# A change to a kernel

A Trainium2 kernel in raw Bass. Each change is traced through the code before it is run; then its result is given, and at the end why.

## The inputs

From the reference program:

~~~python
D_MODEL = 1024
BATCH = 1
SEQ = 1024
DEPTH = 1
DEC_BATCH = 8
DEC_SEQ = 4
PAST_LEN = 2048
PAGE_SIZE = 128
NORM_EPS = 1e-6
GDN_HEADS = 8
GDN_DK = 128
GDN_DV = 128
GDN_CONV = 4
GDN_CHUNK = 64
GDN_QK_WIDTH = GDN_HEADS * GDN_DK
GDN_WIDTH = GDN_HEADS * GDN_DV
GDN_CONV_DIM = 2 * GDN_QK_WIDTH + GDN_WIDTH
SWA_Q_HEADS = 16
SWA_KV_HEADS = 4
SWA_HEAD_DIM = 64
SWA_GROUP = SWA_Q_HEADS // SWA_KV_HEADS
SWA_WIDTH = SWA_Q_HEADS * SWA_HEAD_DIM
SWA_KV_WIDTH = SWA_KV_HEADS * SWA_HEAD_DIM
WINDOW = 128
IN_SIZES = (GDN_QK_WIDTH, GDN_QK_WIDTH, GDN_WIDTH, GDN_WIDTH, GDN_HEADS, GDN_HEADS, SWA_WIDTH, SWA_KV_WIDTH, SWA_KV_WIDTH, D_MODEL, D_MODEL)
IN_DIM = sum(IN_SIZES)
N_GROUPS = 4
EXPERTS_PER_GROUP = 8
N_EXPERTS = N_GROUPS * EXPERTS_PER_GROUP
TOP_K = 2
EXPERT_FF = 512
MOE_BLOCK = 128
kernel_name = 'hybrid_gdn_swa_sink_hmoe_step'
~~~

The reference program's inputs, by name, type and shape:

~~~text
x_prompt: float32 [1, 1024, 1024]
x_sample: float32 [8, 4, 1024]
state_gdn: float32 [1, 8, 8, 128, 128]
state_conv: float32 [1, 8, 3, 3072]
cache_k_win: float32 [1, 8, 128, 4, 64]
cache_v_win: float32 [1, 8, 128, 4, 64]
c_prompt: float32 [1, 1024]
c_sample: float32 [8, 1024]
w_ada: float32 [1, 1024, 6144]
b_ada: float32 [1, 6144]
g_mix_pre: float32 [1, 1024]
g_mix_post: float32 [1, 1024]
g_ffn_pre: float32 [1, 1024]
g_ffn_post: float32 [1, 1024]
w_in: float32 [1, 1024, 7696]
conv_w: float32 [1, 4, 3072]
a_log: float32 [1, 8]
dt_bias: float32 [1, 8]
gdn_norm: float32 [1, 128]
sinks: float32 [1, 16]
w_br_gdn: float32 [1, 1024, 1024]
w_br_swa: float32 [1, 1024, 1024]
w_out: float32 [1, 1024, 1024]
w_group: float32 [1, 1024, 4]
b_group: float32 [1, 4]
w_router: float32 [1, 1024, 32]
b_router: float32 [1, 32]
w_gate: float32 [1, 32, 1024, 512]
w_up: float32 [1, 32, 1024, 512]
w_down: float32 [1, 32, 512, 1024]
~~~

## The kernel

This version passes the check below. Parts that the changes do not touch are left out, as marked.

~~~python
from contextlib import ExitStack
import concourse.bass as bass
from concourse import mybir
ACT = mybir.ActivationFunctionType
ALU = mybir.AluOpType
AX_X = mybir.AxisListType.X
F32 = mybir.dt.float32
F32R = mybir.dt.float32r
I32 = mybir.dt.int32
U32 = mybir.dt.uint32
P = 128
D = 1024
KD = D // P
T = 1024
NB, TS = 8, 4
NS = NB * TS
NT = T // P
TA = T + NS
# ... lines 19 to 21 left out
GQ = QH // KVH
WIN = 128
NG, EG = 4, 8
NE = NG * EG
# ... lines 26 to 35 left out
NOV = (2 * TA - NE) // P
NSLOT = (NE + NOV) * P
# ... lines 38 to 47 left out
    def sb(self, name, shape, dt=F32):
        return self.ctx.enter_context(self.nc.sbuf_tensor(name, shape, dt))
# ... lines 50 to 55 left out
    def sem(self, name):
        return self.ctx.enter_context(self.nc.semaphore(name))
def constants(nc, c, pool):
# ... lines 59 to 95 left out
    for n, step in enumerate(steps):
        step().then_inc(c.made, 1)
        pool.wait_ge(c.made, n + 1)
# ... lines 99 to 105 left out
def front(nc, c, x_prompt, x_sample, c_prompt, c_sample, w_ada, b_ada, g_pre, w_in, a_log, dt_bias, conv_w, state_conv):
    R = 1 + NB
# ... lines 108 to 111 left out
    A = NT + 1
# ... lines 113 to 117 left out
    with ExitStack() as ctx:
# ... lines 119 to 139 left out
        x_loaded = [k.sem(f"in_x_loaded{t}") for t in range(A)]
        zeroed, twos, tanhed, doubled, c_turned, c_copied, g_copied = (k.sem(n) for n in (
# ... lines 142 to 150 left out
        with nc.Block() as block:
            @block.sync
            def _(sp):
# ... lines 154 to 158 left out
                for t in range(A):
                    r = P if t < NT else NS
                    sp.dma_start(x[t][0:r, :], x_prompt[0, t * P:(t + 1) * P, :] if t < NT else x_sample.rearrange("b t d -> (b t) d")).then_inc(x_loaded[t], 16)
# ... lines 162 to 176 left out
            def _(act):
# ... lines 178 to 189 left out
                def root(n, lo, hi, r):
                    act.wait_ge(squared, hi)
                    nc.scalar.activation(lg[0:r, lo:hi], ss[0:r, lo:hi], ACT.Ln, scale=1.0 / D, bias=c.bias[0:r, 0:1]).then_inc(logged, 1)
                    act.wait_ge(logged, n + 1)
                    nc.scalar.activation(rs[0:r, lo:hi], lg[0:r, lo:hi], ACT.Exp, scale=-0.5).then_inc(rooted, 1)
                for t in range(A):
                    r = P if t < NT else NS
                    act.wait_ge(x_loaded[t], 16)
                    if t == 0:
                        act.wait_ge(c.made, N_CONSTANTS)
# ... lines 200 to 222 left out
                nc.scalar.activation(t3[:], t3[:], ACT.Ln, bias=c.bias[:, 3:4]).then_inc(vb, 1)
# ... lines 224 to 229 left out
            def _(dve):
                for b in range(2):
                    nc.vector.memset(B[b][:], 0.0).then_inc(zeroed, 1)
# ... lines 233 to 268 left out
                nc.vector.tensor_tensor(s4(c.hT[:, :, T:TA]), s4(smp[:]), row4(shT[:]), ALU.add).then_inc(smps, 1)
# ... lines 270 to 281 left out
                def step(ins):
                    n[0] += 1
                    ins.then_inc(vv, 1)
                    dve.wait_ge(vv, n[0])
# ... lines 286 to 309 left out
            def _(pe):
                pe.wait_ge(c.made, 2)
# ... lines 312 to 318 left out
                pe.wait_ge(zeroed, 2)
# ... lines 320 to 377 left out
def delta_prompt(nc, c, w_in, gdn_norm, out_state):
    C4 = 4 * P
    C3 = TA // 3
    with ExitStack() as ctx:
# ... lines 382 to 391 left out
        S = k.sb("gd_S", [P, P])
# ... lines 393 to 402 left out
        sem = k.sem
# ... lines 404 to 413 left out
        wt, nw, s_zero, vps, vns, sps, ss, o_sq, o_sum, o_log, o_root, o_gate, o_done, stored = (sem("gd_" + n) for n in (
# ... lines 415 to 425 left out
        with nc.Block() as block:
# ... lines 427 to 433 left out
            def _(sp):
                def load(t, j):
                    sp.dma_start(w[t][:], wsrc[:, :, bass.ds(j * P + (CQ, CK, CV, CZ)[t], P)]).then_inc(w_loaded[t], 16)
                def body(i, nxt):
# ... lines 438 to 446 left out
                    sp.dma_start(out_state[0, 0, bass.ds(i, 1)].rearrange("a k v -> (a k) v"), S[:]).then_inc(stored, 16)
# ... lines 448 to 451 left out
                sp.wait_ge(stored, 16 * H)
# ... lines 453 to 487 left out
            def _(act):
                def evac(t, u, j):
                    done, out = ((qk_proj, qk_evac), (qk_proj, qk_evac), (v_proj, v_evac), (z_proj, z_evac))[t]
                    n = (t * 3 + u, t * 3 + u, u, u)[t]
                    act.wait_ge(done, j * (6 if t < 2 else 3) + n + 1)
# ... lines 493 to 515 left out
                def body(i, nxt):
# ... lines 517 to 523 left out
                    for t in range(2):
                        for g in range(2):
                            n = i * 4 + t * 2 + g + 1
                            act.wait_ge(summed, n)
                            nc.scalar.activation(th[t][:, g * C4:(g + 1) * C4], X[g][t][:], ACT.Ln,
                                                 scale=float(DK) if t == 0 else 1.0, bias=c.bias[:, 2 - t:3 - t]).then_inc(logged, 1)
# ... lines 530 to 569 left out
                    for g in range(2):
                        act.wait_ge(o_sum, i * 2 + g + 1)
                        nc.scalar.activation(DT[g][:], X[g][1][:], ACT.Ln, scale=1.0 / DK, bias=c.bias[:, 0:1]).then_inc(o_log, 1)
# ... lines 573 to 587 left out
            def _(dve):
# ... lines 589 to 606 left out
                def body(i, nxt):
                    dve.wait_ge(stored, i * 16)
# ... lines 609 to 682 left out
            def _(pe):
                def project(t, u, half, j):
                    done = (qk_proj, qk_proj, v_proj, z_proj)[t]
# ... lines 686 to 696 left out
                    if half == 1:
                        last.then_inc(done, 1)
# ... lines 699 to 826 left out
def conv_outputs(nc, c, w_in, out_p, out_s):
    NTL = 3 * H
    R = NB * (CONV - 1)
    with ExitStack() as ctx:
# ... lines 831 to 837 left out
        packed, turned, out, stored = k.sem("co_packed"), k.sem("co_turned"), k.sem("co_out"), k.sem("co_stored")
        with nc.Block() as block:
# ... lines 840 to 858 left out
            def _(sp):
                sp.dma_start(c.wkv[:], kmajor(w_in[0])[:, :, CKB:CKB + 2 * KVH * DH]).then_inc(c.kv_loaded, 16)
                sp.wait_ge(out, 1)
                sp.dma_start(out_s[0].rearrange("b j n -> (b j) n"), rows_s[:]).then_inc(stored, 16)
                sp.dma_start(out_p[0, 0].rearrange("j (n p) -> (j n) p", p=P), rows_p[:]).then_inc(stored, 16)
                sp.wait_ge(stored, 32)
def delta_sample(nc, c, gdn_norm, state_gdn, out_state):
    HS = H * NS
    with ExitStack() as ctx:
# ... lines 868 to 881 left out
        S = [k.sb(f"ds_S{b}", [P, NB, P]) for b in range(2)]
# ... lines 883 to 893 left out
        staged, vps, vns, vms, sps, decayed, updated, stored = (k.sem("ds_" + n) for n in (
# ... lines 895 to 900 left out
        with nc.Block() as block:
            @block.sync
            def _(sp):
                sp.dma_start(gn[:], gdn_norm.rearrange("a d -> d a")).then_inc(gn_loaded, 16)
                with sp.Fori(0, H // 2) as i:
                    for b in range(2):
                        sp.wait_ge(stored, i * 32)
                        sp.dma_start(S[b][:], state_gdn[0, :, bass.ds(i * 2 + b, 1)].rearrange("s a k v -> (a k) s v")).then_inc(s_loaded[b], 16)
                    for b in range(2):
                        sp.wait_ge(updated, i * 4 + b * 2 + 2)
                        sp.dma_start(out_state[0, :, bass.ds(i * 2 + b, 1)].rearrange("s a k v -> (a k) s v"), S[b][:]).then_inc(stored, 16)
                sp.wait_ge(stored, 16 * H)
            @block.gpsimd
            def _(pool):
                n = [0]
                def step(ins):
                    n[0] += 1
                    ins.then_inc(pools, 1)
                    pool.wait_ge(pools, n[0])
# ... lines 920 to 926 left out
                with pool.Fori(0, H // 2) as i:
                    for b in range(2):
                        hh = i * 2 + b
                        pool.wait_ge(sps, i * 4)
                        nc.gpsimd.tensor_tensor(nwm[b][:], bm[:], nwT[:, bass.ds(hh * NS, NS)].unsqueeze(1).to_broadcast([P, NB, NS]), ALU.mult).then_inc(staged, 1)
# ... lines 932 to 939 left out
            def _(act):
# ... lines 941 to 951 left out
                nc.scalar.activation(sq[:, HS:2 * HS], B[0][:, HS:2 * HS], ACT.Ln, bias=c.bias[:, 1:2]).then_inc(act_s, 1)
# ... lines 953 to 965 left out
                nc.scalar.activation(r[:], B[7][:, 0:HS], ACT.Ln, scale=1.0 / DK, bias=c.bias[:, 0:1]).then_inc(act_s, 1)
# ... lines 967 to 969 left out
            def _(dve):
                n = [0]
                def step(ins):
                    n[0] += 1
                    ins.then_inc(vec, 1)
                    dve.wait_ge(vec, n[0])
# ... lines 976 to 1011 left out
                with dve.Fori(0, H // 2) as i:
                    for b in range(2):
# ... lines 1014 to 1017 left out
                        nc.vector.tensor_tensor(vnm[b][:], vn[b][:].unsqueeze(1).to_broadcast([NS, NB, P]), cm[:].unsqueeze(2).to_broadcast([NS, NB, P]), ALU.mult).then_inc(vms, 1)
# ... lines 1019 to 1085 left out
def window_tokens(nc, c, w_in, cache_k, cache_v, outs):
    KV = KVH * DH
    with ExitStack() as ctx:
# ... lines 1089 to 1092 left out
        q_loaded, mul, out, stored, old, cleared = (k.sem("wt_" + n) for n in ("q_loaded", "mul", "out", "stored", "old", "cleared"))
        N = 4
        with nc.Block() as block:
            @block.sync
            def _(sp):
# ... lines 1098 to 1101 left out
                sp.dma_start(outs[4][0, 0].rearrange("w h d -> w (h d)"), klast[:]).then_inc(stored, 16)
                sp.dma_start(outs[5][0, 0].rearrange("w h d -> w (h d)"), c.vtok[:, NT, :]).then_inc(stored, 16)
                for s in range(NB):
                    at = slice(s * TS, (s + 1) * TS)
                    sp.dma_start(outs[8][0, s, WIN - TS:WIN].rearrange("w h d -> w (h d)"), c.ks[at, 0:KV]).then_inc(stored, 16)
                    sp.dma_start(outs[9][0, s, WIN - TS:WIN].rearrange("w h d -> w (h d)"), c.ks[at, KV:2 * KV]).then_inc(stored, 16)
                sp.wait_ge(stored, 16 * (2 + 2 * NB))
# ... lines 1109 to 1138 left out
def window_prompt(nc, c, w_in, sinks):
# ... lines 1140 to 1142 left out
    with ExitStack() as ctx:
# ... lines 1144 to 1159 left out
        sk_loaded, made, staged, proj, evacs = (k.sem("wp_" + n) for n in ("sk_loaded", "made", "staged", "proj", "evac"))
# ... lines 1161 to 1168 left out
        with nc.Block() as block:
# ... lines 1170 to 1183 left out
            def _(pool):
                steps = [nc.gpsimd.memset(kT[:, 0:WIN], 0.0), nc.gpsimd.memset(mask[:], 0.0)]
                n = 0
                for ins in steps:
                    n += 1
                    ins.then_inc(made, 1)
                    pool.wait_ge(made, n)
                for ap, base, pattern, channel in ((mask[:], 0, [[0, 2], [1, W2]], -1), (mask[:], WIN, [[0, 2], [-1, W2]], 1)):
                    n += 1
                    nc.gpsimd.affine_select(out=ap, in_=ap, compare_op=ALU.is_ge, fill=NEG, base=base, pattern=pattern, channel_multiplier=channel).then_inc(made, 1)
                    pool.wait_ge(made, n)
                nc.gpsimd.memset(mask[:, 0, 0:WIN], NEG).then_inc(made, 1)
                with pool.Fori(0, KVH) as i:
                    pool.wait_ge(outs_, i * NT)
                    nc.gpsimd.tensor_copy(vh[:], c.vtok[:, :, bass.ds(i * DH, DH)]).then_inc(staged, 1)
                    for q in range(NT):
# ... lines 1200 to 1202 left out
                        nc.gpsimd.tensor_tensor(s[b][:], s[b][:], rd[b][:].unsqueeze(2).to_broadcast([P, GQ, W2]), ALU.mult).then_inc(normed, 1)
            @block.scalar
            def _(act):
# ... lines 1206 to 1209 left out
                def body(i, nxt):
# ... lines 1211 to 1214 left out
                    for q in range(NT):
# ... lines 1216 to 1218 left out
                        for g in range(GQ):
                            last = nc.scalar.activation(s[b][:, g, :], s[b][:, g, :], ACT.Exp, bias=nm[b][:, g:g + 1], accum_out=sm[b][:, g:g + 1])
# ... lines 1221 to 1234 left out
            def _(dve):
# ... lines 1236 to 1238 left out
                dve.wait_ge(made, 5)
                with dve.Fori(0, KVH) as i:
# ... lines 1241 to 1248 left out
                    for q in range(NT):
# ... lines 1250 to 1253 left out
                        for m in range(2):
                            nc.vector.scalar_tensor_tensor(s[b][:].rearrange("p (t a) k -> p a t k", a=2)[:, m], sc[b][m][:].rearrange("p (g k) -> p g k", g=2), SCALE,
                                                           mask[:, min(q, 1), :].unsqueeze(1).to_broadcast([P, 2, W2]), ALU.mult, ALU.add).then_inc(masked, 1)
# ... lines 1257 to 1275 left out
            def _(pe):
                pe.wait_ge(made, 1)
# ... lines 1278 to 1329 left out
def window_sample(nc, c, cache_k, cache_v, sinks):
# ... lines 1331 to 1334 left out
    with ExitStack() as ctx:
# ... lines 1336 to 1355 left out
        with nc.Block() as block:
# ... lines 1357 to 1365 left out
            def _(pool):
                n = [0]
                def step(ins):
                    n[0] += 1
                    ins.then_inc(pools, 1)
                    pool.wait_ge(pools, n[0])
                def select(ap, op, fill, base, pattern, channel):
                    step(nc.gpsimd.affine_select(out=ap, in_=ap, compare_op=op, fill=fill, base=base, pattern=pattern, channel_multiplier=channel))
                step(nc.gpsimd.memset(mrow[:], 1.0))
                new = mrow[:, WIN:NK]
                select(new, ALU.is_ge, 0.0, 0, [[-1, NS]], 1)
                new = new.rearrange("p (b r) -> p b r", r=TS)
                select(new, ALU.is_ge, 0.0, TS - 1, [[TS, NB], [0, TS]], -1)
# ... lines 1379 to 1384 left out
            def _(pe):
# ... lines 1386 to 1395 left out
                for b in range(2):
# ... lines 1397 to 1417 left out
                    for x in range(HB):
                        for h in range(KVH):
                            for par in range(2):
                                dst = B[0][par * DH:(par + 1) * DH, 0:2 * KVH * NS // 2].rearrange("p (n u x r) -> p n u x r", n=KVH, u=2, x=HB)[:, h, :, x, :]
                                rows = lambda ap: ap[:, h, x * 32:x * 32 + GQ * TS].rearrange("p (u a r) -> p u a r", u=2, a=2)[:, :, par, :]
                                nc.tensor.matmul(dst, vc[b][:, x, h * DH:(h + 1) * DH], rows(ptc), start=True, stop=False)
                                last = nc.tensor.matmul(dst, c.ks[:, KV + h * DH:KV + (h + 1) * DH], rows(ptn), start=False, stop=True)
                    last.then_inc(pes, 1)
            @block.scalar
            def _(act):
                for b in range(2):
                    act.wait_ge(vec, V0 + V_ * b + 10)
                    for h in range(KVH):
                        last = nc.scalar.activation(s[:, h, :], s[:, h, :], ACT.Exp, bias=nm[:, h:h + 1], accum_out=sm[:, h:h + 1])
# ... lines 1432 to 1437 left out
            def _(dve):
                n = [0]
                def step(ins):
                    n[0] += 1
                    ins.then_inc(vec, 1)
                    dve.wait_ge(vec, n[0])
# ... lines 1444 to 1453 left out
                for b in range(2):
# ... lines 1455 to 1460 left out
                    for m in range(2):
                        step(nc.vector.scalar_tensor_tensor(s[:, 2 * m:2 * m + 2, :], B[4 + m][:, 0:2 * NK].rearrange("p (h k) -> p h k", h=2), SCALE,
                                                            mask[:, b, :].unsqueeze(1).to_broadcast([P, 2, NK]), ALU.mult, ALU.add))
# ... lines 1464 to 1470 left out
                    step(nc.vector.tensor_tensor(s[:], s[:], rd[:].unsqueeze(2).to_broadcast([P, KVH, NK]), ALU.mult))
                    dve.wait_ge(pes, 1 + 4 * b + 4)
                    step(nc.vector.tensor_copy(c.obT[:, :, T + b * NS // 2:T + (b + 1) * NS // 2], B[0][:, 0:KVH * NS].rearrange("p (n x) -> p n x", n=2 * KVH)))
def merge(nc, c, w_in, w_br_gdn, w_br_swa):
    G = 3
    R = TA // G
    FT = D // P
    STEPS = G * FT
    with ExitStack() as ctx:
# ... lines 1480 to 1484 left out
        zero = k.sb("mg_zero", [P, D])
        pm = [[k.psum(f"mg_psum{b}{q}") for q in range(4)] for b in range(2)]
        w_loaded = [k.sem(f"mg_w_loaded{q}") for q in range(4)]
        stored = [k.sem(f"mg_stored{b}") for b in range(2)]
        w_high, w_low, x_round, x_low, x_high, x_high_b, mul, tanhed, halved, added, cleared, padded = (k.sem("mg_" + n) for n in (
            "w_high", "w_low", "x_rounded", "x_low", "x_high", "x_high_b", "mul", "tanhed", "halved", "added", "cleared", "padded"))
# ... lines 1491 to 1507 left out
        with nc.Block() as block:
# ... lines 1509 to 1525 left out
                        load_next(g * FT + FT - 1, 0)
            @block.gpsimd
            def _(pool):
                nc.gpsimd.memset(zero[:], 0.0).then_inc(cleared, 1)
                pool.wait_ge(cleared, 1)
                pool.dma_start(c_merged[:, :, TA:(NT + 1) * P], zero[:, 0:KD * (P - NS)].rearrange("p (k q) -> p k q", k=KD)).then_inc(padded, 16)
                pool.dma_start(c.yb[NE * P:NSLOT].rearrange("(b p) d -> p b d", p=P), zero[:].unsqueeze(1).to_broadcast([P, NOV, D])).then_inc(padded, 16)
                for g in range(G):
                    pool.wait_ge(x_low, 3 * g + 3)
                    nc.gpsimd.tensor_tensor(high_of(2, g), x_of(2, g), xl[2][:].bitcast(F32), ALU.subtract).then_inc(x_high_b, 1)
                pool.wait_ge(padded, 32)
            @block.tensor
            def _(pe):
# ... lines 1539 to 1559 left out
            def _(act):
# ... lines 1561 to 1574 left out
                def body(g, j, s, b, nxt):
# ... lines 1576 to 1588 left out
                    act.dma_start(c.merged[bass.ds(j * P, P), g * R:(g + 1) * R], out[b][:]).then_inc(stored[b], 16)
# ... lines 1590 to 1595 left out
                for b in range(2):
                    act.wait_ge(stored[b], 16 * STEPS // 2)
            @block.vector
            def _(dve):
# ... lines 1600 to 1613 left out
                def body(g, j, s, b, nxt):
# ... lines 1615 to 1628 left out
                    if g == 0 and not isinstance(j, int):
                        dve.wait_ge(stored[b], (j - b) * 8)
                    else:
                        dve.wait_ge(stored[b], (s - b) * 8)
# ... lines 1633 to 1646 left out
def out_project(nc, c, x_prompt, x_sample, w_out, g_post, g_pre, w_group, b_group, w_router, b_router):
    NL = NG + NE
    with ExitStack() as ctx:
# ... lines 1650 to 1662 left out
        r_loaded, rows, grows, g_ready, s_ready = (k.sem("op_" + n) for n in ("wr_loaded", "rows_loaded", "gains_loaded", "gate_ready", "scale_ready"))
        m_loaded, x_loaded, h_stored = ([k.sem(f"op_{n}{b}") for b in range(2)] for n in ("m_loaded", "x_loaded", "h_stored"))
        cleared, mixed, squared, logged, rooted, us, x1s, vs, h2s, turned, t_act, t_dve, routed, l_out = (k.sem("op_" + n) for n in (
            "cleared", "mixed", "squared", "logged", "rooted", "u", "x1", "v", "h2", "turned", "t_act", "t_dve", "routed", "l_out"))
# ... lines 1667 to 1669 left out
        with nc.Block() as block:
            @block.sync
            def _(sp):
                def load(t, b, r=P):
                    sp.dma_start(k3(mT[b][:]), merged[:, :, bass.ds(t * P, P)]).then_inc(m_loaded[b], 16)
                    src = x_sample.rearrange("b t d -> (b t) d") if r == NS else x_prompt[0, bass.ds(t * P, P), :]
                    sp.dma_start(x[b][0:r, :], src).then_inc(x_loaded[b], 16)
# ... lines 1677 to 1689 left out
            def _(pool):
                for n, r in enumerate((gate, scale, shift)):
                    nc.gpsimd.memset(r[:, 1, :], 0.0).then_inc(cleared, 1)
                def body(t, b, i, _):
                    pool.wait_ge(h2s, t + 1)
                    r = NS if isinstance(t, int) else P
                    pool.dma_start(c.h2[bass.ds(t * P, r), :], hb[b][0:r, :]).then_inc(h_stored[b], 16)
# ... lines 1697 to 1729 left out
            def _(act):
                act.wait_ge(cleared, 3)
                for n, r in ((2, gate), (4, scale), (3, shift)):
                    load_rows(act, r, c.mod, n, rows)
# ... lines 1734 to 1741 left out
                def norm(n, src, b, scale_bias):
                    nc.scalar.activation(junk[:], src, ACT.Square, accum_out=ss[b][:]).then_inc(squared, 1)
                    act.wait_ge(squared, n + 1)
                    nc.scalar.activation(lg[b][:], ss[b][:], ACT.Ln, scale=1.0 / D, bias=scale_bias).then_inc(logged, 1)
                    act.wait_ge(logged, n + 1)
                    nc.scalar.activation(rs[b][:], lg[b][:], ACT.Exp, scale=-0.5).then_inc(rooted, 1)
                def body(t, b, i, last_tile):
                    act.wait_ge(mixed, t + 1)
                    norm(t * 2, M[b][:], 0, c.bias[:, 1:2])
                    act.wait_ge(x1s, t + 1)
                    norm(t * 2 + 1, c.x1[:, bass.ds(t, 1), :].rearrange("p a d -> p (a d)"), 1, c.bias[:, 0:1])
# ... lines 1753 to 1756 left out
            def _(dve):
                dve.wait_ge(rows, 3 * ROWS_DMAS)
# ... lines 1759 to 1764 left out
                def body(t, b, i, m):
# ... lines 1766 to 1770 left out
                    dve.wait_ge(x_loaded[b], i * 16 + 16)
# ... lines 1772 to 1784 left out
def route(nc, c, w_gate, w_up, w_down):
    NT1 = NT + 1
    L = c.logits
    with ExitStack() as ctx:
# ... lines 1789 to 1797 left out
        thr, gts, nov = k.sb("rt_thr", [NE, MAXB - 1]), k.sb("rt_gts", [NE, MAXB - 1]), k.sb("rt_nov", [NE, 1])
        iota_e, iota_b = k.sb("rt_iota_e", [P, NE]), k.sb("rt_iota_b", [1, NOV])
        off, pos, far = k.sb("rt_off", [P, NE]), k.sb("rt_pos", [P, NT1, NE]), k.sb("rt_far", [P, NT1, NE])
        ends, cmp_, ob = k.sb("rt_ends", [1, NE]), k.sb("rt_cmp", [1, NOV, NE]), k.sb("rt_ob", [1, NOV])
# ... lines 1802 to 1813 stand in the diff
            def _(sp):
                for b in range(2):
                    for u in range(UNITS):
                        sp.dma_start(c.wl[b][u][:], expert_unit(w_gate, w_up, w_down, u, b)).then_inc(c.w_loaded[b][u], 16)
            @block.gpsimd
            def _(pool):
                nc.gpsimd.iota(iw[:], [[-1, NE]], base=NE, channel_multiplier=0, allow_small_or_imprecise_dtypes=True).then_inc(made, 1)
                nc.gpsimd.iota(iota_e[:], [[P, NE]], base=0, channel_multiplier=0, allow_small_or_imprecise_dtypes=True).then_inc(made, 1)
                nc.gpsimd.iota(iota_b[:], [[1, NOV]], base=0, channel_multiplier=0, allow_small_or_imprecise_dtypes=True).then_inc(made, 1)
# ... lines 1823 to 1829 stand in the diff
                pool.wait_ge(vec, ROUTE_STEPS)
                for t in range(NT1):
                    r = P if t < NT else NS
                    for n in range(2):
                        pool.indirect_dma_start(c.slot_tok[:], bass.IndirectOffsetOnAxis(ap=c.slot[0:r, 2 * t + n:2 * t + n + 1], axis=0),
# ... lines 1835 to 1844 left out
            def _(pe):
                pe.wait_ge(vec, 35)
                flat = lambda ap: ap.rearrange("p t e -> p (t e)")
                nc.tensor.matmul(ppos[:, 0:NT1 * NE], c.before[:], flat(both[:]), start=True, stop=False)
                nc.tensor.matmul(ppos[:, 0:NT1 * NE], c.ones[:], flat(pre[:]), start=False, stop=True).then_inc(ranked, 1)
                nc.tensor.matmul(pcnt[0:NE, 0:1], total[:], c.ones[:, 0:1], start=True, stop=True).then_inc(counted, 1)
                pe.wait_ge(vec, 37)
                nc.tensor.matmul(pov[:, 0:NE], nov[:].to_broadcast([NE, P]), c.before[0:NE, 0:NE], start=True, stop=True)
                nc.tensor.matmul(pov[:, NE:2 * NE], nov[:].to_broadcast([NE, P]), c.upper[0:NE, 0:NE], start=True, stop=True).then_inc(overs, 1)
                pe.wait_ge(vec, ROUTE_STEPS + 1)
                nc.tensor.transpose(ppos[:, 0:NSLOT // P], ids_f[:], c.ident[0:NSLOT // P, 0:NSLOT // P]).then_inc(ids_turned, 1)
            @block.vector
            def _(dve):
                v = nc.vector
                def step(ins):
                    steps[0] += 1
                    ins.then_inc(vec, 1)
                    dve.wait_ge(vec, steps[0])
                dve.wait_ge(made, MADE)
# ... lines 1864 to 1868 left out
                step(v.tensor_tensor(goh[:], goh[:], iw[:, 0:NG].unsqueeze(1).to_broadcast([P, NT1, NG]), ALU.mult))
# ... lines 1870 to 1872 left out
                step(v.tensor_tensor(E[:].rearrange("p t (g e) -> p t g e", g=NG), le.rearrange("p t (g e) -> p t g e", g=NG),
                                     goh[:].unsqueeze(3).to_broadcast([P, NT1, NG, EG]), ALU.add))
                for n, mx in ((0, m1), (1, m2)):
# ... lines 1876 to 1879 left out
                    step(v.tensor_tensor(val[:], val[:], iw[:].unsqueeze(1).to_broadcast([P, NT1, NE]), ALU.mult))
# ... lines 1881 to 1902 left out
                step(v.tensor_copy(pos[:].rearrange("p t e -> p (t e)"), ppos[:, 0:NT1 * NE]))
                step(v.tensor_scalar(far[:], pos[:], float(P), None, ALU.is_ge))
                dve.wait_ge(overs, 1)
                step(v.tensor_scalar(off[:], pov[:, 0:NE], float(NE - 1), float(P), ALU.add, ALU.mult))
                step(v.tensor_tensor(off[:], off[:], iota_e[:], ALU.subtract))
                step(v.tensor_tensor(far[:], far[:], off[:].unsqueeze(1).to_broadcast([P, NT1, NE]), ALU.mult))
                step(v.tensor_tensor(pos[:], pos[:], far[:], ALU.add))
                step(v.tensor_tensor(pos[:], pos[:], iota_e[:].unsqueeze(1).to_broadcast([P, NT1, NE]), ALU.add))
# ... lines 1911 to 1914 left out
                step(v.tensor_tensor(cmp_[:], ends[:].unsqueeze(1).to_broadcast([1, NOV, NE]), iota_b[:].unsqueeze(2).to_broadcast([1, NOV, NE]), ALU.is_le))
                step(v.tensor_reduce(ob[:], cmp_[:], AX_X, ALU.add))
                step(v.tensor_copy(c.over[:, 0:NOV], ob[:]))
                step(v.tensor_copy(c.over[:, NOV:NOV + 1], ends[:, NE - 1:NE]))
                step(v.tensor_copy(c.slot[:], slotf[:].rearrange("p t n -> p (t n)")))
                assert steps[0] == ROUTE_STEPS, steps[0]
                dve.wait_ge(ids_loaded, 16)
# ... lines 1922 to 1927 stand in the diff
        return pmajor((w_gate, w_up)[u // 2][0, bass.ds(e, 1)].rearrange("a k n -> (a k) n"))[:, 4 * (u % 2):4 * (u % 2) + 4, :]
    return pmajor(w_down[0, bass.ds(e, 1)].rearrange("a k n -> (a k) n"))[:, 2 * (u - 4):2 * (u - 3), :].rearrange("p k (c n) -> p (k c) n", c=2)
UNITS = 6
def experts(nc, c, w_gate, w_up, w_down):
    with ExitStack() as ctx:
        k = Kit(nc, ctx)
# ... lines 1934 to 1940 stand in the diff
        th, two, gu = (k.sb("ex_" + n, [P, FF]) for n in ("th", "two", "gu"))
        ah, al = (k.sb("ex_" + n, [P, FF], F32R) for n in ("ah", "al"))
        TT = [k.psum(f"ex_T{b}") for b in range(2)]
# ... lines 1944 to 1949 stand in the diff
            body(0, 0, 0, 0, True)
            with eng.Fori(0, NE // 2 - 1) as i:
                body(i * 2 + 1, 1, i, i, True)
# ... lines 1953 to 1956 left out
        def before(e, n):
            return n if is_first(e) else e * UNITS + (n - 2)
# ... lines 1959 to 1962 left out
        with nc.Block() as block:
            @block.sync
            def _(sp):
                def load(e, b, u):
                    sp.dma_start(wl[b][u][:], expert_unit(w_gate, w_up, w_down, u, e)).then_inc(w_loaded[b][u], 16)
                def ups(e, b):
                    for u in range(4):
                        sp.wait_ge(used, before(e, u + 1))
                        load(e + 2, b, u)
                def downs(e, b):
                    for h in range(2):
                        sp.wait_ge(used, before(e, 5 + h))
# ... lines 1975 to 1984 left out
            def _(pool):
                def gather(e, b):
                    if not (isinstance(e, int) and e < 2):
                        pool.wait_ge(turned, e + -1)
# ... lines 1989 to 2007 stand in the diff
                    pe.wait_ge(x_loaded[b], n * 16 + 16)
                    pe.wait_ge(t_low, e * 2)
                    for m in range(KD):
# ... lines 2011 to 2033 left out
                def downs(e, b):
                    pe.wait_ge(a_low, e + 1)
                    pe.wait_ge(y_act, e)
                    pe.wait_ge(y_dve, e)
# ... lines 2038 to 2057 left out
            def _(act):
# ... lines 2059 to 2063 left out
                def up_high(e, b, n, u):
                    high(e, b, n, u, up_slot(e, b, u), before(e, u))
                def down_high(e, b, n, h):
                    high(e, b, n, 4 + h, down_slot(b, h), e * UNITS + (8 + h) if not (isinstance(e, int) and e == NE - 1) else 6 * NE - 2 + h)
                def x_high(e):
                    act.wait_ge(turned, e + 1)
                    for m in range(2):
                        nc.scalar.activation(xh[:, m * 512:(m + 1) * 512], TT[m][:], ACT.Copy).then_inc(t_high, 1)
# ... lines 2072 to 2084 stand in the diff
                        a_split(e + -1)
                        down_high(e + -1, 1 - b, i, 0)
                    act.wait_ge(used, before(e, 2))
                    nc.scalar.activation(th[:], pg[:], ACT.Tanh, scale=0.5).then_inc(tanhed, 1)
# ... lines 2089 to 2094 left out
                        x_high(e + 1)
                        up_high(e + 1, 1 - b, n1, 2)
                    else:
# ... lines 2098 to 2112 stand in the diff
                    dve.wait_ge(w_high, count + 1)
                    nc.vector.tensor_tensor(wl_r[b][u][:], wl[b][u][:], wh[at][:].bitcast(F32), ALU.subtract).then_inc(low_v, 1)
                def up_low(e, b, u):
                    low(b, u, up_slot(e, b, u), before(e, u))
# ... lines 2117 to 2124 left out
                def out(e, b, n, done):
                    dve.wait_ge(used, done)
                    dve.wait_ge(stored[b], n * 16)
                    nc.vector.tensor_copy(y[b][:, 512:D], pd[:, 512:D]).then_inc(y_dve, 1)
                def body(e, b, n, i, nxt):
# ... lines 2130 to 2141 left out
                    dve.wait_ge(used, before(e, 4))
# ... lines 2143 to 2148 left out
                    if not is_first(e):
                        out(e + -1, 1 - b, i, before(e, 6))
# ... lines 2151 to 2156 left out
def overflow_experts(nc, c, w_gate, w_up, w_down):
    with ExitStack() as ctx:
# ... lines 2159 to 2161 left out
        idx = k.sb("ov_idx", [P, 1], U32)
        seen = k.sb("ov_seen", [1, 1])
# ... lines 2164 to 2168 left out
        w_loaded, x_loaded, stored, idxs, turned, t_act, t_dve, ups, tanhed, twos, prods, aturned, a_out, downed, y_act, y_dve = (k.sem("ov_" + n) for n in (
            "w_loaded", "x_loaded", "stored", "idx", "turned", "t_act", "t_dve", "up", "tanhed", "two", "prod", "aturned", "a_out", "downed", "y_act", "y_dve"))
        def blocks(eng, body):
            with eng.Fori(0, NOV) as n:
# ... lines 2173 to 2175 left out
        with nc.Block() as block:
# ... lines 2177 to 2185 left out
            def _(pool):
                def body(n, e):
                    pool.wait_ge(turned, n)
# ... lines 2189 to 2195 stand in the diff
                def body(n_, e):
                    pe.wait_ge(x_loaded, n_ * 16 + 16)
                    for n in range(KD):
# ... lines 2199 to 2212 left out
                    pe.wait_ge(y_act, n_)
                    pe.wait_ge(y_dve, n_)
# ... lines 2215 to 2221 left out
            def _(act):
                def body(n, e):
# ... lines 2224 to 2230 left out
                    act.wait_ge(stored, n * 16)
                    nc.scalar.activation(y[:, 0:512], pd[:, 0:512], ACT.Copy).then_inc(y_act, 1)
                    act.wait_ge(y_act, n + 1)
                    act.wait_ge(y_dve, n + 1)
                    act.dma_start(c.yb[bass.ds(n * P + NE * P, P), :], y[:]).then_inc(stored, 16)
                blocks(act, body)
                act.wait_ge(stored, act.value_load(c.over[0:1, NOV:NOV + 1], min_val=0, max_val=NOV) * 16)
                nc.scalar.activation(th[0:1, 0:1], c.bias[0:1, 0:1], ACT.Copy)
            @block.vector
            def _(dve):
                def body(n, e):
# ... lines 2242 to 2249 left out
                    dve.wait_ge(stored, n * 16)
                    nc.vector.tensor_copy(y[:, 512:D], pd[:, 512:D]).then_inc(y_dve, 1)
                blocks(dve, body)
def combine(nc, c, g_post, y_prompt, y_sample):
    WAYS = 4
    with ExitStack() as ctx:
# ... lines 2256 to 2259 left out
        idx = [k.sb(f"cb_idx{b}", [P, 2], U32) for b in range(WAYS)]
        wt = [k.sb(f"cb_wt{b}", [P, 2]) for b in range(WAYS)]
        ss, lg, rs = (k.sb("cb_" + n, [P, 1]) for n in ("ss", "lg", "rs"))
        rows, gains, ready = k.sem("cb_rows_loaded"), k.sem("cb_gain_loaded"), k.sem("cb_gate_ready")
        loaded, stored = ([k.sem(f"cb_{n}{b}") for b in range(WAYS)] for n in ("loaded", "stored"))
        idxs, wts, firsts, fs, squared, logged, rooted, scaled, outs_ = (k.sem("cb_" + n) for n in ("idx", "wt", "first", "f", "squared", "logged", "rooted", "scaled", "out"))
        def rows_of(t):
            return NS if isinstance(t, int) else P
        with nc.Block() as block:
            @block.sync
            def _(sp):
                load_rows(sp, gate, c.mod, 5, rows)
                sp.dma_start(gpost[:], g_post[0:1, :].to_broadcast([P, D])).then_inc(gains, 16)
                def body(t, b, i, m):
                    sp.wait_ge(outs_, t + 1)
                    dst = y_sample.rearrange("b t d -> (b t) d") if m else y_prompt[0, bass.ds(t * P, P), :]
                    sp.dma_start(dst, o[b][0:rows_of(t), :]).then_inc(stored[b], 16)
                tiles9(sp, body, WAYS)
                for b in range(WAYS):
                    sp.wait_ge(stored[b], 16 * (NT // WAYS + (b == 0)))
            @block.gpsimd
            def _(pool):
                for t in range(NT + 1):
# ... lines 2283 to 2287 left out
                    nc.gpsimd.tensor_copy(idx[b][:], c.slot[:, 2 * t:2 * t + 2]).then_inc(idxs, 1)
                    nc.gpsimd.tensor_copy(wt[b][:], c.weight[:, t, :]).then_inc(wts, 1)
                    pool.wait_ge(idxs, t + 1)
                    for n, y in enumerate((y1, y2)):
                        pool.indirect_dma_start(y[b][0:r, :], None, c.yb[:], bass.IndirectOffsetOnAxis(ap=idx[b][0:r, n:n + 1], axis=0)).then_inc(loaded[b], 16)
            @block.scalar
            def _(act):
                nc.scalar.preload_act_table_set('natural_log_exp_and_others')
                def body(t, b, i, m):
# ... lines 2297 to 2300 left out
                    nc.scalar.activation(lg[0:r, :], ss[0:r, :], ACT.Ln, scale=1.0 / D, bias=c.bias[0:r, 0:1]).then_inc(logged, 1)
# ... lines 2302 to 2305 left out
            def _(dve):
                dve.wait_ge(rows, ROWS_DMAS)
# ... lines 2308 to 2311 left out
                def body(t, b, i, m):
# ... lines 2313 to 2320 left out
                    dve.wait_ge(stored[b], i * 16)
# ... lines 2322 to 2325 left out
def channel_mixer(nc, c, k, x_prompt, x_sample, w_out, g_mix_post, g_ffn_pre, g_ffn_post, w_group, b_group, w_router, b_router,
                  w_gate, w_up, w_down, outs, upto=99):
    c.x1 = k.sb("x1", [P, NT + 1, D])
    c.logits = k.sb("logits", [P, NT + 1, NG + NE])
# ... lines 2330 to 2335 stand in the diff
        ke = Kit(nc, ctx)
        slots = [[ke.sb_reused(f"ex_w{b}{u}", [P, 4, FF]) for u in range(UNITS)] for b in range(2)]
        c.wl, c.wl_r = ([[slot[n] for slot in row] for row in slots] for n in range(2))
# ... lines 2339 to 2362 left out
def scratch(nc, c):
    c.h2 = nc.dram_tensor("h2_scratch", [TA, D], F32).ap()
    c.slot_tok = nc.dram_tensor("slot_token_scratch", [NSLOT, 1], I32).ap()
    c.yb = nc.dram_tensor("expert_out_scratch", [NSLOT, D], F32).ap()
def shared(nc, c, k):
    c.ident, c.ones, c.upper, c.before = (k.sb(n, [P, P]) for n in ("ident", "ones", "upper", "before"))
    c.seq_ones, c.seq_upper = k.sb("seq_ones", [NS, NS]), k.sb("seq_upper", [NS, NS])
    c.levels = k.sb("levels", [P, 7, P])
    c.bias = k.sb("bias", [P, 5])
    c.made = k.sem("constants_made")
def program(nc, x_prompt, x_sample, state_gdn, state_conv, cache_k_win, cache_v_win, c_prompt, c_sample, w_ada, b_ada,
# ... lines 2374 to 2379 left out
    with ExitStack() as ctx:
# ... lines 2381 to 2383 left out
        with ExitStack() as mixer:
            k = Kit(nc, mixer)
            c.hT, c.hT_r = k.sb_reused("hT", [P, KD, TA])
# ... lines 2387 to 2393 left out
            c.oaT, c.oaT_r = k.sb_reused("oaT", [P, H, TA])
# ... lines 2395 to 2397 left out
            c.obT, c.obT_r = k.sb_reused("obT", [P, QH * DH // P, TA])
# ... lines 2399 to 2444 left out
~~~

## The check

Each version is built for the chip and then run in the instruction-level simulator with its race detector on. The run must end, and the outputs must be finite and agree with the reference within bounds. A version can fail by a data race, a semaphore race, a deadlock, NaN or inf, wrong values, a read of memory that it has not written, or a refusal by the build. The simulator fills memory that was never written with NaN and refuses most reads of bytes that still belong to an earlier tile. The race detector takes semaphore waits and drains, with what follows from them, as order. Queue order serves between TensorE's matmuls and transposes, except in the row-tile case below; on another engine it does not order a compute instruction's write after an earlier compute instruction's read, whatever the distance. It also counts as data races, when nothing orders them, two engines on one PSUM bank and 32-partition quadrant, reads included; two matmuls from different row tiles of one tiling mode into one bank and quadrant; and two Pool instructions in which different Q7 cores both read or both write the same 16 partitions, the cores being counted from each operand's start partition. A wait on an engine's compute instruction covers its earlier compute instructions. Most reads of SBUF or PSUM bytes last written under another tensor's name are refused, padding included.

## Change 1, to the kernel above

~~~diff
--- before.py
+++ after.py
@@ -1802,12 +1802,13 @@
         slotf = k.sb("rt_slotf", [P, NT1, 2])
         tok = k.sb("rt_tok", [P, NT1], I32)
         empty = k.sb("rt_empty", [P, NSLOT // P], I32)
+        iota_s, hole, rows = (k.sb("rt_" + n, [P, NSLOT // P]) for n in ("iota_s", "hole", "rows"))
         ids_i, ids_f = k.sb("rt_ids_i", [NSLOT // P, P], I32), k.sb("rt_ids_f", [NSLOT // P, P])
         ppos, pcnt, pov = k.psum("rt_pos_psum"), k.psum("rt_cnt_psum"), k.psum("rt_ov_psum")
         made, vec, exped, ranked, counted, overs, cleared, scattered, ids_loaded, ids_turned = (k.sem("rt_" + n) for n in (
             "made", "dve", "exped", "ranked", "counted", "overs", "cleared", "scattered", "ids_loaded", "ids_turned"))
         bc = lambda ap, n: ap.unsqueeze(2).to_broadcast([P, NT1, n])
-        MADE = 7
+        MADE = 8
         with nc.Block() as block:
             steps = [0]
             @block.sync
@@ -1823,7 +1824,8 @@
                 nc.gpsimd.iota(thr[:], [[P, MAXB - 1]], base=P, channel_multiplier=0, allow_small_or_imprecise_dtypes=True).then_inc(made, 1)
                 nc.gpsimd.iota(tok[:], [[P, NT1]], base=0, channel_multiplier=1).then_inc(made, 1)
                 nc.gpsimd.memset(pre[:, 0, :], 0.0).then_inc(made, 1)
-                nc.gpsimd.memset(empty[:], 0).then_inc(made, 1)
+                nc.gpsimd.memset(empty[:], TA).then_inc(made, 1)
+                nc.gpsimd.iota(iota_s[:], [[P, NSLOT // P]], base=0, channel_multiplier=1, allow_small_or_imprecise_dtypes=True).then_inc(made, 1)
                 pool.wait_ge(made, MADE)
                 pool.dma_start(c.slot_tok.rearrange("(p b) a -> p (b a)", p=P), empty[:]).then_inc(cleared, 16)
                 pool.wait_ge(cleared, 16)
@@ -1922,6 +1924,9 @@
                 step(v.tensor_copy(ids_f[:], ids_i[:]))
                 dve.wait_ge(ids_turned, 1)
                 step(v.tensor_copy(c.ids[:], ppos[:, 0:NSLOT // P]))
+                step(v.tensor_scalar(hole[:], ppos[:, 0:NSLOT // P], float(TA), float(NSLOT), ALU.is_ge, ALU.mult))
+                step(v.tensor_tensor(rows[:], iota_s[:], hole[:], ALU.add))
+                step(v.tensor_copy(c.rows[:], rows[:]))
 ROUTE_STEPS = 54
 def expert_unit(w_gate, w_up, w_down, u, e):
     if u < 4:
@@ -1934,7 +1939,7 @@
         wl, wl_r, w_loaded = c.wl, c.wl_r, c.w_loaded
         HR = 4
         wh = [k.sb(f"ex_wh{u}", [P, 4, FF], F32R) for u in range(HR)]
-        idx = [k.sb(f"ex_idx{b}", [P, 1], U32) for b in range(2)]
+        idx, row = ([k.sb(f"ex_{n}{b}", [P, 1], U32) for b in range(2)] for n in ("idx", "row"))
         seen = k.sb("ex_seen", [1, 1])
         x, y = ([k.sb(f"ex_{n}{b}", [P, D]) for b in range(2)] for n in ("x", "y"))
         xh, xl = (k.sb(f"ex_{n}", [P, D], F32R) for n in ("xh", "xl"))
@@ -1944,6 +1949,7 @@
         pg, pu, pa = k.psum("ex_gate"), k.psum("ex_up"), k.psum("ex_aT")
         pd = k.psum("ex_down", (P, D))
         x_loaded, stored = ([k.sem(f"ex_{n}{b}") for b in range(2)] for n in ("x_loaded", "stored"))
+        zeroed, ridx = k.sem("ex_zeroed"), k.sem("ex_row_idx")
         used, w_high, low_v, low_p, idxs, turned, t_high, t_low, tanhed, twos, prods, aturned, a_high, a_low, y_act, y_dve = (k.sem("ex_" + n) for n in (
             "used", "w_high", "w_low_dve", "w_low_pool", "idx", "turned", "x_high", "x_low", "tanhed", "two", "prod", "aturned", "a_high", "a_low", "y_act", "y_dve"))
         def rounds(eng, body):
@@ -1989,19 +1995,35 @@
                     nc.gpsimd.tensor_copy(idx[b][:], c.ids[:, bass.ds(e, 1)]).then_inc(idxs, 1)
                     pool.wait_ge(idxs, e + 1)
                     nc.gpsimd.tensor_tensor(seen[:], c.bias[0:1, 0:1], c.bias[0:1, 0:1], ALU.add)
-                    pool.indirect_dma_start(x[b][:], None, c.h2[:], bass.IndirectOffsetOnAxis(ap=idx[b][:, 0:1], axis=0)).then_inc(x_loaded[b], 16)
+                    pool.indirect_dma_start(x[b][:], None, c.h2[:], bass.IndirectOffsetOnAxis(ap=idx[b][:, 0:1], axis=0), bounds_check=TA - 1,
+                                            oob_is_err=False).then_inc(x_loaded[b], 16)
+                def scatter(e, b):
+                    nc.gpsimd.tensor_copy(row[b][:], c.rows[:, bass.ds(e, 1)]).then_inc(ridx, 1)
+                    pool.wait_ge(ridx, e + 1)
+                    pool.wait_ge(y_act, e + 1)
+                    pool.wait_ge(y_dve, e + 1)
+                    nc.gpsimd.tensor_tensor(seen[:], c.bias[0:1, 0:1], c.bias[0:1, 0:1], ALU.add)
+                    pool.indirect_dma_start(c.yb[:], bass.IndirectOffsetOnAxis(ap=row[b][:, 0:1], axis=0), y[b][:], None, bounds_check=NSLOT - 1,
+                                            oob_is_err=False).then_inc(stored[b], 16)
                 def low_last(e, b):
                     pool.wait_ge(w_high, e * UNITS + 10 if not (isinstance(e, int) and e == NE - 1) else 6 * NE)
                     nc.gpsimd.tensor_tensor(wl_r[b][5][:], wl[b][5][:], wh[down_slot(b, 1)][:].bitcast(F32), ALU.subtract).then_inc(low_p, 1)
+                for b in range(2):
+                    nc.gpsimd.memset(x[b][:], 0.0).then_inc(zeroed, 1)
+                pool.wait_ge(zeroed, 2)
                 for e in range(3):
                     gather(e, e % 2)
                 with pool.Fori(0, NE // 2 - 2) as i:
                     for b in range(2):
                         gather(i * 2 + (b + 3), 1 - b)
                         low_last(i * 2 + b, b)
+                        scatter(i * 2 + b, b)
                 gather(NE - 1, 1)
                 for e in range(NE - 4, NE):
                     low_last(e, e % 2)
+                    scatter(e, e % 2)
+                for b in range(2):
+                    pool.wait_ge(stored[b], 16 * NE // 2)
             @block.tensor
             def _(pe):
                 def turn(e, b, n):
@@ -2072,13 +2094,10 @@
                 def a_split(e):
                     act.wait_ge(aturned, e + 1)
                     nc.scalar.activation(ah[:], pa[:], ACT.Copy).then_inc(a_high, 1)
-                def store(e, b, n, done):
+                def out(e, b, n, done):
                     act.wait_ge(used, done)
                     act.wait_ge(stored[b], n * 16)
                     nc.scalar.activation(y[b][:, 0:512], pd[:, 0:512], ACT.Copy).then_inc(y_act, 1)
-                    act.wait_ge(y_act, e + 1)
-                    act.wait_ge(y_dve, e + 1)
-                    act.dma_start(c.yb[bass.ds(e * P, P), :], y[b][:]).then_inc(stored[b], 16)
                 def body(e, b, n, i, nxt):
                     up_high(e, b, n, 3)
                     if not is_first(e):
@@ -2098,15 +2117,13 @@
                         for h in range(2):
                             down_high(e, b, n, h)
                     if not is_first(e):
-                        store(e + -1, 1 - b, i, before(e, 6))
+                        out(e + -1, 1 - b, i, before(e, 6))
                 for u in range(3):
                     up_high(0, 0, 0, u)
                 x_high(0)
                 rounds(act, body)
                 a_split(NE - 1)
-                store(NE - 1, 1, NE // 2 - 1, 6 * NE)
-                for b in range(2):
-                    act.wait_ge(stored[b], 16 * NE // 2)
+                out(NE - 1, 1, NE // 2 - 1, 6 * NE)
             @block.vector
             def _(dve):
                 def low(b, u, at, count):
@@ -2189,7 +2206,8 @@
                     nc.gpsimd.tensor_copy(idx[:], c.ids[:, bass.ds(n + NE, 1)]).then_inc(idxs, 1)
                     pool.wait_ge(idxs, n + 1)
                     nc.gpsimd.tensor_tensor(seen[:], c.bias[0:1, 0:1], c.bias[0:1, 0:1], ALU.add)
-                    pool.indirect_dma_start(x[:], None, c.h2[:], bass.IndirectOffsetOnAxis(ap=idx[:, 0:1], axis=0)).then_inc(x_loaded, 16)
+                    pool.indirect_dma_start(x[:], None, c.h2[:], bass.IndirectOffsetOnAxis(ap=idx[:, 0:1], axis=0), bounds_check=TA - 1,
+                                            oob_is_err=False).then_inc(x_loaded, 16)
                 blocks(pool, body)
             @block.tensor
             def _(pe):
@@ -2330,6 +2348,7 @@
     c.weight = k.sb("weight", [P, NT + 1, 2])
     c.slot = k.sb("slot", [P, 2 * (NT + 1)], U32)
     c.ids = k.sb("slot_tokens", [P, NSLOT // P], U32)
+    c.rows = k.sb("slot_rows", [P, NSLOT // P], U32)
     c.over = k.sb("over", [1, NOV + 1], I32)
     out_project(nc, c, x_prompt, x_sample, w_out, g_mix_post, g_ffn_pre, w_group, b_group, w_router, b_router)
     with ExitStack() as ctx:
~~~

### Trace

1. The diff in order.
- Route allocation: adds `iota_s`, `hole`, `rows` (`[P, 48]` F32); `MADE` goes 7 to 8.
- Route Pool: `empty` is filled with `TA` instead of 0; a new iota writes `iota_s` and increments `made`.
- Route DVE: three steps after `c.ids`, writing `hole`, `rows`, `c.rows`.
- Experts: adds `row[b]` and semaphores `zeroed`, `ridx`.
- Experts Pool: gather gets `bounds_check=TA - 1`; `x[b]` is cleared once; a new `scatter` writes `c.yb` and increments `stored[b]`.
- Experts ACT: `store` becomes `out`; its DMA, its waits on `y_act` and `y_dve`, and the final `stored` waits go.
- Overflow Pool: gather gets `bounds_check=TA - 1`.
- Channel mixer: adds `c.rows`, `[P, 48]` U32.

2. Sizes: TA = 1024 + 32 = 1056. NOV = (2112 - 32) // 128 = 16. NSLOT = 48 * 128 = 6144, so `NSLOT // P` is 48. A slot that no token fills now holds 1056 instead of 0, one past the last row of `c.h2`.

3. Is `MADE` right? The increments are `iw`, `iota_e`, `iota_b`, `thr`, `tok`, `pre`, `empty`: seven. The iota of `iota_s` makes eight. Pool and DVE both wait for `MADE`, so `iota_s` is written before DVE reads it.

4. Do the DVE steps disturb the count? `assert steps[0] == ROUTE_STEPS` runs before `ids_f`. That copy is 55, which PE awaits as `ROUTE_STEPS + 1`; `c.ids` is 56 and the new steps are 57, 58, 59. Each awaits its own increment. The PSUM read of `ppos` follows `ids_turned`, and the instruction has a single PSUM input, which the Trainium skill's PSUM page allows VectorE.

5. Values: `iota_s[p, b] = 128*b + p`, the slot whose token is `c.ids[p, b]`. A filled slot keeps its number; a hole becomes at least 6144 and at most 12287, all exact in fp32. With `NSLOT - 1` as the bound, the holes are to be dropped. `combine` gathers by `c.slot`, which names filled slots, so unwritten `yb` rows of holes are not selected by it.

6. Expert x: who writes the hole rows of `x[b]`? `nc.gpsimd.memset(x[b][:], 0.0)` covers all 128 rows under the same name, and `pool.wait_ge(zeroed, 2)` precedes the first gather. Later holes keep an earlier expert's finite rows. Their outputs are dropped. This closes for the main experts.

7. Can Pool now block in a cycle? First trip: `gather(3, 1)` needs turned 2; `low_last(0, 0)` needs `w_high` 10; `scatter(0, 0)` needs `y_act` and `y_dve` 1. ACT calls `out(0, ...)` in its body for expert 1, after `x_high(2)`, whose x came from `gather(2)` before the loop. Middle: `gather(e + 1)` follows `scatter(e - 3)`, whose y is made in body `e - 2`, ahead of the turn of `e + 1` in body `e`. Last: i = 13 gathers 29 and 30 and scatters 26 and 27; then gather 31 and scatters 28 to 31. `scatter(30)` stands before `low_last(31)`, but `out(30)` needs only `before(31, 6)` = 190 uses, ahead of the last down projection. No cycle shows in the printed lines.

8. Counts of `stored[b]`: sixteen scatters each, 256 at the end, equal to `16 * NE // 2`. `out(e)` waits `(e // 2) * 16` before rewriting `y[b]`, so y reuse is ordered. The removed final ACT waits reappear on Pool.

9. Is `row[b]` reused safely? `scatter(e)` rewrites `row[b]` before it waits for `y_act >= e + 1`. The scatter of `e - 2` read that tensor for its offsets. The preceding `low_last(e)` wait reaches ACT work ahead of `out(e)`, and ACT's last `out` was for `e - 1`, which awaited the other buffer's `stored`. So completion of DMA `e - 2` is not awaited. Pool did await `ridx` of `e - 1`, an instruction issued after that DMA; a wait on an engine's compute instruction covers its earlier compute instructions. If the offsets are read as part of the Pool instruction (the Trainium skill's DMA page says Q7 cores generate SWDGE descriptors), this is ordered; if the read is charged to the transfer, it is a race. Left open as a possible fault.

10. Overflow gather: who writes hole rows of its `x[:]`? Formerly holes carried token 0 and the gather filled all 128 rows. Now an index of 1056 exceeds `TA - 1` and the row is skipped, `oob_is_err=False`. The hunk adds no memset, unlike the experts hunk. The printed overflow Pool lines go from `pool.wait_ge(turned, n)` to the copy of the index, a dummy add and the gather. PE then waits `x_loaded, n_ * 16 + 16` and runs `for n in range(KD)`, which turns the x columns across all partitions. Allocation lines and lines 2177 to 2185 are left out; nothing printed clears x.

11. When does that matter? `act.value_load(c.over[0:1, NOV:NOV + 1]...) * 16` shows the number of live blocks is data dependent. Average load is 2112 / 32 = 66 of 128 slots, so an overflow needs about double the average in one expert. All 1024 prompt tokens share the modulation rows (`load_rows(act, r, c.mod, ...)`), which pulls their logits the same way, and one group choice decides both experts of a token, so skew is plausible. The last active overflow block of an expert has holes unless that expert's remainder is a multiple of 128. Its hole rows in the first block are then never written under this tensor's name.

12. Remaining: `c.rows` adds 192 bytes per partition, small; `seen` is reused by Pool as before. The yb rows of different scatters are disjoint.

13. Weighing: main experts close on the memset and `stored` counts. The offset rewrite of `row[b]` is a possible race. The overflow gather leaves unwritten rows that PE reads whenever one overflow block runs, and the experts' clearing of `x[b]` has no counterpart there. The forecast is a read of unwritten memory in the overflow pass, with a pass remaining if the inputs never overflow.

Verdict before the run: it reads memory that it has not written, or goes out of bounds (chance of passing: 33 in 100).

### Result

The version failed with a data race.

~~~text
RaceCondition: Single-core race (core 0)
WRITE(ex_row0) without proper synchronization with prior op READ(ex_row0) that updates ex_stored0 to 16, but this WRITE only waited on ex_stored0 >= 0 since its last clear or decrement (32 increments before that are not counted).
Prior Instruction I-8815 :  PL DMACopy out=[dt.float32@expert_out_scratch_set:[[1024, 6144], [1, 1024]]] in=[dt.float32@ex_y0_set:[[1024, 128], [1, 1024]], dt.uint32@ex_row0_set:[[1, 128], [1, 1]], R[Pool_val_6143_8813]] queue=qPoolDynamic mode=Copy oob_is_err=False cce_op=AluOpType.bypass single_packet=False ant_dge_precooked=False  update:S[ex_stored0]+=16
Current Instruction I-8802 :  PL TensorCopy out=[dt.uint32@ex_row0_set:[[1, 128], [1, 1]]] in=[dt.uint32@slot_rows_set:R[Pool_tmp_8805][[48, 128], [1, 1]]]  update:S[ex_row_idx]++1
~~~

## Trying a fix

Step 9 found this. I-8815, the scatter DMA, reads `ex_row0` and raises `ex_stored0` to 16; I-8802, the copy for the next expert of buffer 0, rewrites it with `ex_stored0` awaited only at 0. The copy needs the count of that buffer's earlier scatters awaited first.

~~~diff
--- before.py
+++ after.py
@@ -1998,5 +1998,6 @@
                     pool.indirect_dma_start(x[b][:], None, c.h2[:], bass.IndirectOffsetOnAxis(ap=idx[b][:, 0:1], axis=0), bounds_check=TA - 1,
                                             oob_is_err=False).then_inc(x_loaded[b], 16)
-                def scatter(e, b):
+                def scatter(e, b, n):
+                    pool.wait_ge(stored[b], n * 16)
                     nc.gpsimd.tensor_copy(row[b][:], c.rows[:, bass.ds(e, 1)]).then_inc(ridx, 1)
                     pool.wait_ge(ridx, e + 1)
@@ -2018,9 +2019,9 @@
                         gather(i * 2 + (b + 3), 1 - b)
                         low_last(i * 2 + b, b)
-                        scatter(i * 2 + b, b)
+                        scatter(i * 2 + b, b, i)
                 gather(NE - 1, 1)
                 for e in range(NE - 4, NE):
                     low_last(e, e % 2)
-                    scatter(e, e % 2)
+                    scatter(e, e % 2, e // 2)
                 for b in range(2):
                     pool.wait_ge(stored[b], 16 * NE // 2)
~~~

Before scatter `e`, buffer `b` has had `e // 2` scatters, so the wait for that many times 16 covers the last read of `row[b]`; the tail waits 224 and 240. Only issued DMAs are awaited, so no cycle arises. `idx[b]` is already guarded by `turned`. The large risk is the overflow gather of step 10: it skips hole rows of an `x` that no printed line clears, and fails if any overflow block runs. Chance of passing: 58 in 100.

The patched version passed the check.

The pass confirms that the wait on `stored[b]` closes the race on `row[b]`; the patched version was not run on a chip. It cures the fault, giving up only overlap of the index copy with the scatter two experts earlier. The forecast that the overflow gather "fails if any overflow block runs" is too strong: a full block has no holes, and left-out lines may clear `x`. The pass does not show whether a block ran.

## Why change 1 failed

The deciding rule comes from the message: the read of the offsets belongs to the DMA until its own increment, so a later compute instruction on the issuing engine does not end it. Before the change this store used no offset tile; ACT stored `y[b]` at an address computed from `e`. For a chip it is unclear: the Trainium skill's DMA page says Q7 cores generate SWDGE descriptors, but a late read would send rows to wrong slots.

The trace in hindsight. Step 9 found the right pair and the missing wait, then left it "open as a possible fault". It let the `ridx` wait count through "a wait on an engine's compute instruction covers its earlier compute instructions", which was not shown to reach a DMA's transfer.

The printed `gather` shows the kind of link that was missing: before rewriting `idx[b]` it does `pool.wait_ge(turned, e + -1)`, and PE reaches that turn only after `x_loaded[b]`. `scatter` has no such link. It depends on no input, so it should have stood above the overflow case.

Steps 10 to 13 forecast a read of unwritten overflow rows. The patched version keeps that gather unchanged and passed, so the check does not meet that fault. Step 11's "never written under this tensor's name" and step 13's "whenever one overflow block runs" are too strong: the pass does not bear the first out, and the second forgets a full block.

To carry over. When a new indirect DMA takes offsets from a reused tile, check that the next write of that tile waits, directly or through a chain, for the DMA's own completion; a later compute instruction on the issuing engine does not stand in for it.
